# A change to a kernel

A Trainium2 kernel in Tile. Each change is traced through the code before it is run; then its result is given, and at the end why.

## The inputs

From the reference program:

~~~python
D_MODEL = 1024
BATCH = 1
SEQ = 256
DEPTH = 4
GRID_W = 64
CTX_LEN = 256
N_MIXERS = 4
N_GM = (DEPTH + 3) // 4
N_AT = (DEPTH + 2) // 4
N_HY = (DEPTH + 1) // 4
N_SSD = DEPTH // 4
NORM_EPS = 1e-6
FFN_HIDDEN = -(-8 * D_MODEL // (3 * 256)) * 256
GM_CHUNK = 128
GM_WIDTH = 2 * D_MODEL
GM_GROUPS = 8
AT_HEAD_DIM = 64
AT_Q_HEADS = D_MODEL // AT_HEAD_DIM
AT_KV_HEADS = 4
AT_Q_BLOCK = 128
ROPE_THETA = 10000.0
HY_ORDER = 2
HY_SHORT = 3
HY_BANDS = 16
HY_EMB = 1 + 2 * HY_BANDS
HY_FILT_W = 64
HY_FILT_OUT = 2 * (HY_ORDER - 1) * D_MODEL
HY_TARGET = 1e-2
HY_FAST_PCT = 0.3
HY_SLOW_PCT = 1.5
HY_MAX_DECAY = math.log(HY_TARGET) / HY_FAST_PCT
HY_MIN_DECAY = math.log(HY_TARGET) / HY_SLOW_PCT
SSD_INNER = 2 * D_MODEL
SSD_HEAD_DIM = 64
SSD_HEADS = SSD_INNER // SSD_HEAD_DIM
SSD_GROUPS = 4
SSD_STATE = 128
SSD_CONV = 3
SSD_CHUNK = 128
SSD_CONV_DIM = SSD_INNER + 2 * SSD_GROUPS * SSD_STATE
SSD_PROJ = SSD_INNER + SSD_CONV_DIM + 2 * SSD_HEADS
F32 = jnp.float32
~~~

The reference program's inputs, by name, type and shape:

~~~text
x: float32 [1, 256, 1024]
c: float32 [1, 1024]
ctx: float32 [1, 256, 1024]
c_ctx: float32 [1024]
norm1_g: float32 [4, 1024]
norm2_g: float32 [4, 1024]
mod_w: float32 [4, 1024, 6144]
mod_b: float32 [4, 6144]
ffn_w_in: float32 [4, 1024, 5632]
ffn_w_out: float32 [4, 2816, 1024]
final_g: float32 [1024]
gm_w_in: float32 [1, 1024, 4096]
gm_ln_g: float32 [1, 2048]
gm_ln_b: float32 [1, 2048]
gm_ws: float32 [1, 8, 128, 128]
gm_bs: float32 [1, 8, 128]
gm_w_out: float32 [1, 2048, 1024]
at_w_qkv: float32 [1, 1024, 1536]
at_q_g: float32 [1, 64]
at_k_g: float32 [1, 64]
at_w_out: float32 [1, 1024, 1024]
hy_w_in: float32 [1, 1024, 3072]
hy_conv_w: float32 [1, 3, 3072]
hy_conv_b: float32 [1, 3072]
hy_filt_w1: float32 [1, 33, 64]
hy_filt_b1: float32 [1, 64]
hy_filt_w2: float32 [1, 64, 64]
hy_filt_b2: float32 [1, 64]
hy_filt_w3: float32 [1, 64, 2048]
hy_filt_freq: float32 [1, 64]
hy_skip: float32 [1, 1024]
hy_w_out: float32 [1, 1024, 1024]
ssd_w_in: float32 [1, 1024, 5184]
ssd_conv_w: float32 [1, 3, 3072]
ssd_conv_b: float32 [1, 3072]
ssd_a_log: float32 [1, 2, 32]
ssd_dt_bias: float32 [1, 2, 32]
ssd_d_skip: float32 [1, 32]
ssd_norm_g: float32 [1, 2048]
ssd_w_out: float32 [1, 2048, 1024]
~~~

## The kernel

This version passes the check below. Parts that the changes do not touch are left out, as marked.

~~~python
import math
import numpy as np
import concourse.bass as bass
import concourse.tile as tile
from concourse import mybir
F32 = mybir.dt.float32
BF16 = mybir.dt.bfloat16
F32R = mybir.dt.float32r
I32 = mybir.dt.int32
AF = mybir.ActivationFunctionType
ALU = mybir.AluOpType
AX = mybir.AxisListType
P = 128
D = 1024
KT = D // P
SEQ = 256
CTX = 256
T = SEQ + CTX
DEPTH = 4
EPS = 1e-6
FFN = 2816
FT = FFN // P
GW = 2048
HEADS, KVH, HD = 16, 4, 64
SI = 2048
SG, SN, SH = 4, 128, 32
AHEAD = 100
class Trunk:
    def __init__(self, tc, I, stack):
        self.tc, self.nc, self.I = tc, tc.nc, I
        nc = self.nc
        E = stack.enter_context
        self.cp = E(tc.tile_pool(name="consts", bufs=1))
        self.xp = E(tc.tile_pool(name="xres", bufs=1))
        self.wp = E(tc.tile_pool(name="wring", bufs=3))
        self.mp_guard = tc.tile_pool(name="modw", bufs=3, side="right")
        self.mp = self.mp_guard.__enter__()
        self.hp = E(tc.tile_pool(name="hmod", bufs=1))
        self.tp = E(tc.tile_pool(name="tmp", bufs=2))
        self.pm = E(tc.tile_pool(name="pmm", bufs=8, space=bass.MemoryType.PSUM))
        self.modT, self.G = {}, {}
    def tmp(self, cols=T, dt=F32, tag="t", bufs=4):
        return self.tp.tile([P, cols], dt, tag=tag, bufs=bufs, name=tag)
    def psum(self):
        return self.pm.tile([P, 512], F32, tag="mm", name="mm")
    def load(self, name, shape, pool=None, tag=None):
        t = (pool or self.cp).tile(list(shape), F32, tag=tag or name, name=name)
        (self.nc.gpsimd if pool else self.nc.sync).dma_start(t, self.I[name])
        return t
    def setup(self):
        nc = self.nc
        self.ident = self.load("ident", [P, P])
        self.ones = self.cp.tile([P, P], F32, tag="ones", name="ones")
        nc.vector.memset(self.ones, 1.0)
        cs = self.load("cT", [P, KT, 2])
        self.cst = self.cp.tile([P, KT, 32], F32, tag="cst", name="cst")
        nc.vector.memset(self.cst, 0.0)
        nc.scalar.activation(self.cst[:, :, 0:2], cs, AF.Silu)
        self.cbc = self.mp.tile([P, 2, D], F32, tag="cbc", name="cbc", bufs=1)
        nc.sync.dma_start(self.cbc, self.I["cc"].partition_broadcast(P))
        nc.scalar.activation(self.cbc, self.cbc, AF.Silu)
        self.modb = self.load("modb", [P, DEPTH, 48, 2])
        self.ng = self.load("ng", [P, DEPTH, 2, KT, 2])
        self.fg = self.load("fg", [P, KT])
        self.x = []
        for k in range(KT):
            t = self.xp.tile([P, T], F32, tag=f"x{k}", name=f"x{k}")
            nc.sync.dma_start(t, self.I["xT"][k])
            self.x.append(t)
    def mod_tiles(self, i):
        if i not in self.modT:
            self.modT[i] = self.cp.tile([P, 48, 2], F32, tag="modT", name="modT", bufs=2)
            self.G[i] = self.cp.tile([P, 2, KT, 2], F32, tag="modG", name="modG", bufs=2)
        return self.modT[i], self.G[i]
    def mod_gain(self, i, n):
        m, g = self.mod_tiles(i)
        v = 32 if n else 8
        self.nc.vector.scalar_tensor_tensor(g[:, n], m[:, v:v + 8, :], 1.0, self.ng[:, i, n], ALU.add, ALU.mult)
    def mod_first(self, pool):
        nc = self.nc
        m, g = self.mod_tiles(0)
        ps = self.psum()
        for kt in range(KT):
            for h in range(2):
                w = pool.tile([P, 1024], F32, tag="wm0", name="wm0", bufs=16)
                nc.sync.dma_start(w, self.I["modw0"][kt, h])
                for jj in range(2):
                    j = 2 * h + jj
                    nc.tensor.matmul(ps[32 * j:32 * j + 32, :], self.cst[:, kt, :],
                                     w[:, jj * 512:(jj + 1) * 512], start=(kt == 0), stop=(kt == KT - 1))
        s = self.tmp(tag="t")
        nc.scalar.copy(s, ps)
        pt = self.psum()
        for b in range(4):
            nc.tensor.transpose(pt[:, b * P:(b + 1) * P], s[:, b * P:(b + 1) * P], self.ident)
        nc.vector.tensor_tensor(
            m[:, 0:16, :].rearrange("p (j b) v -> p j b v", j=4),
            pt.rearrange("p (b j v) -> p j b v", b=4, j=4)[:, :, :, 0:2],
            self.modb[:, 0, 0:16, :].rearrange("p (j b) v -> p j b v", j=4), ALU.add)
        self.mod_gain(0, 0)
    def mod(self, i, feats=range(48)):
        nc = self.nc
        m, g = self.mod_tiles(i)
        for f in feats:
            w = self.mp.tile([P, D], F32, tag="wmod", name="wmod", bufs=2)
            nc.sync.dma_start(w, self.I["modwT"][i, f])
            for v in range(2):
                u = self.mp.tile([P, D], BF16, tag="modu", name="modu", bufs=1)
                nc.vector.scalar_tensor_tensor(u, w, 1.0, self.cbc[:, v], ALU.mult, ALU.mult, accum_out=m[:, f, v:v + 1])
            if f % 8 == 7:
                s = slice(f - 7, f + 1)
                nc.vector.tensor_tensor(m[:, s], m[:, s], self.modb[:, i, s], ALU.add)
            if f in (15, 39):
                self.mod_gain(i, f // 32)
    def mod_done(self):
        self.mp_guard.__exit__(None, None, None)
    def vec(self, i, v):
        return self.modT[i][:, v * 8:(v + 1) * 8, :]
    def rsqrt(self, m):
        nc = self.nc
        n = m.shape[-1]
        y = self.tp.tile([P, 2, 8], F32, tag="rs", name="rs", bufs=6)
        t, q = y[:, 0, :n], y[:, 1, :n]
        nc.vector.tensor_scalar(t.bitcast(I32), m.bitcast(I32), 1, None, ALU.logical_shift_right)
        nc.vector.tensor_scalar(t.bitcast(I32), t.bitcast(I32), -1, 0x5F3759DF, ALU.mult, ALU.add)
        for _ in range(3):
            nc.vector.tensor_tensor(q, t, t, ALU.mult)
            nc.vector.scalar_tensor_tensor(q, m, -0.5, q, ALU.mult, ALU.mult)
            nc.vector.scalar_tensor_tensor(t, q, 1.5, t, ALU.add, ALU.mult)
        return t
    def rstd(self, tiles, n, count):
        nc = self.nc
        acc = self.tmp(tag="sqa", bufs=1)[:, :n]
        first = None
        for k, t in enumerate(tiles):
            sq = self.tmp(tag="sq", bufs=2)[:, :n]
            nc.scalar.activation(sq, t, AF.Square)
            if k == 0:
                first = sq
            else:
                nc.vector.tensor_tensor(acc, first if k == 1 else acc, sq, ALU.add)
        ps = self.psum()
        nt = n // P
        for t in range(nt):
            nc.tensor.matmul(ps[:, t:t + 1], acc[:, t * P:(t + 1) * P], self.ones[:, 0:1], start=True, stop=True)
        m = self.tp.tile([P, 8], F32, tag="ms", name="ms", bufs=2)[:, :nt]
        nc.vector.tensor_scalar(m, ps[:, :nt], 1.0 / count, EPS, ALU.mult, ALU.add)
        r = self.rsqrt(m)
        R = self.psum()
        dg = self.tmp(tag="dg", bufs=1)
        for t in range(nt):
            s = slice(t * P, (t + 1) * P)
            nc.vector.tensor_scalar(dg[:, s], self.ident, r[:, t:t + 1], None, ALU.mult)
            nc.tensor.matmul(R[:, s], self.ones, dg[:, s], start=True, stop=True)
        return R[:, :n]
    def normed(self, i, which, c0=0, c1=T):
        nc = self.nc
        R = self.rstd([x[:, c0:c1] for x in self.x], c1 - c0, D)
        sh = self.vec(i, 0 if which == 0 else 3)
        G = self.G[i][:, which]
        H = []
        for k in range(KT):
            hi = self.hp.tile([P, T], F32R, tag=f"hh{k}", name=f"hh{k}")
            lo = self.hp.tile([P, T], F32R, tag=f"hl{k}", name=f"hl{k}")
            t = self.tmp(tag="t")
            nc.vector.tensor_tensor(t[:, c0:c1], self.x[k][:, c0:c1], R, ALU.mult)
            for s in range(c0 // 256, c1 // 256):
                cs = slice(s * 256, s * 256 + 256)
                nc.vector.tensor_scalar(t[:, cs], t[:, cs], G[:, k, s:s + 1], sh[:, k, s:s + 1], ALU.mult, ALU.add)
            nc.scalar.copy(hi[:, c0:c1], t[:, c0:c1])
            (nc.gpsimd if k % 2 else nc.vector).tensor_tensor(lo[:, c0:c1], t[:, c0:c1], hi[:, c0:c1].bitcast(F32),
                                                              ALU.subtract)
            H.append((hi, lo))
        return H
    def split(self, hi, lo, src):
        self.nc.scalar.copy(hi, src)
        return self.nc.vector.tensor_tensor(lo, src, hi.bitcast(F32), ALU.subtract)
    def wpiece(self, ap, cols):
        nc = self.nc
        with self.tc.high_priority(AHEAD):
            raw = self.wp.tile([P, 1024], F32, tag="raw", name="raw")
            nc.sync.dma_start(raw[:, :cols], ap)
            hi = self.wp.tile([P, 1024], F32R, tag="whi", name="whi", bufs=2)
            lo = self.wp.tile([P, 1024], F32R, tag="wlo", name="wlo", bufs=2)
            self.split(hi[:, :cols], lo[:, :cols], raw[:, :cols])
        return hi, lo
    def mm3(self, out, sh, sl, mh, ml, start, stop):
        nc = self.nc
        nc.tensor.matmul(out, sh, mh, start=start, stop=False)
        nc.tensor.matmul(out, sh, ml, start=False, stop=False)
        nc.tensor.matmul(out, sl, mh, start=False, stop=stop)
    def gemm(self, w, nk, groups, rhs, n, evac, mts=2):
        kc = 1024 // (mts * P)
        for g in groups:
            ps = [self.psum() for _ in range(mts)]
            for k0 in range(0, nk, kc):
                kn = min(kc, nk - k0)
                hi, lo = self.wpiece(w[g][:, k0 * mts * P:(k0 + kn) * mts * P], kn * mts * P)
                R = [rhs(k0 + kk) for kk in range(kn)]
                for m in range(mts):
                    for kk in range(kn):
                        k = k0 + kk
                        c = (kk * mts + m) * P
                        rh, rl = R[kk]
                        self.mm3(ps[m][:, :n], hi[:, c:c + P], lo[:, c:c + P], rh, rl, k == 0, k == nk - 1)
            evac(g, [p[:, :n] for p in ps])
    def gemm_tok(self, w, nk, chunks, H, tts, evac):
        for c in chunks:
            ps = [self.psum() for _ in tts]
            for k0 in range(0, nk, 2):
                hi, lo = self.wpiece(w[c][:, k0 * 512:(k0 + 2) * 512], 1024)
                for n, tt in enumerate(tts):
                    for kk in range(2):
                        k = k0 + kk
                        hh, hl = H[k]
                        s = slice(tt * P, (tt + 1) * P)
                        self.mm3(ps[n], hh[:, s], hl[:, s], hi[:, kk * 512:(kk + 1) * 512],
                                 lo[:, kk * 512:(kk + 1) * 512], k == 0, k == nk - 1)
            evac(c, ps)
    def residual(self, i, v, c0, c1):
        nc = self.nc
        gate = self.vec(i, v)
        def evac(g, ps):
            for m in range(len(ps)):
                k = len(ps) * g + m
                for s in range(2):
                    a, b = max(c0, s * 256), min(c1, s * 256 + 256)
                    if a < b:
                        nc.vector.scalar_tensor_tensor(self.x[k][:, a:b], ps[m][:, a - c0:b - c0],
                                                       gate[:, k, s:s + 1], self.x[k][:, a:b], ALU.mult, ALU.add)
        return evac
    def gmlp(self, i):
        nc = self.nc
        GC, NG = 4, 8
        H = self.normed(i, 0)
        with self.tc.tile_pool(name="gmlp", bufs=1, reuse_waits="tile") as gp:
            ld = lambda name, shape: self.load(name, shape, pool=gp)
            wsT = ld("gm_wsT", [P, NG, P])
            lg = ld("gm_g", [P, 16])
            lb = ld("gm_b", [P, 16])
            bs = gp.tile([P, NG, P], F32, tag="bs", name="bs")
            nc.gpsimd.dma_start(bs, self.I["gm_bs"].partition_broadcast(P))
            rs = gp.tile([P, NG, P], F32, tag="rs", name="rs")
            for j in range(2):
                ps = self.psum()
                nc.tensor.matmul(ps, self.ones, wsT[:, 4 * j:4 * j + 4, :].rearrange("p a b -> p (a b)"),
                                 start=True, stop=True)
                nc.scalar.copy(rs[:, 4 * j:4 * j + 4, :].rearrange("p a b -> p (a b)"), ps)
            rest = list(range(16, 48))
            def mod_some(n, ins):
                with self.tc.issue_after(ins.ins):
                    self.mod(i, [rest.pop(0) for _ in range(min(n, len(rest)))])
            V = [gp.tile([P, GW], F32, tag=f"v{t}", name=f"v{t}") for t in range(4)]
            st = [gp.tile([P, 4, 6], F32, tag=f"st{t}", name=f"st{t}") for t in range(4)]
            def evac_v(c, ps):
                for t in range(4):
                    s = V[t][:, c * 512:(c + 1) * 512]
                    nc.scalar.activation(s, ps[t], AF.Gelu)
                    ins = nc.vector.bn_stats(st[t][:, c, :], s)
                mod_some(2, ins)
            self.gemm_tok(self.I["gm_wv"], KT, range(4), H, range(4), evac_v)
            for t in range(4):
                mv = gp.tile([P, 2], F32, tag="mv", name="mv", bufs=2)
                nc.vector.bn_aggr(mv, st[t])
                nc.vector.tensor_scalar(mv[:, 1:2], mv[:, 1:2], EPS, None, ALU.add)
                r = self.rsqrt(mv[:, 1:2])
                for c in range(4):
                    s = V[t][:, c * 512:(c + 1) * 512]
                    nc.vector.tensor_scalar(s, s, mv[:, 0:1], r, ALU.subtract, ALU.mult)
            Y = []
            U = {}
            def mix(c):
                g = c // 2
                ps = self.psum()
                for t in range(4):
                    nc.tensor.matmul(ps[:, t * P:(t + 1) * P], V[t][:, c * P:(c + 1) * P], wsT[:, g, :],
                                     start=True, stop=True)
                tb = gp.tile([P, P], F32, tag="tb", name="tb", bufs=2)
                nc.vector.scalar_tensor_tensor(tb, rs[:, g, :], lb[:, c:c + 1], bs[:, g, :], ALU.mult, ALU.add)
                y = U.pop(c)
                m = self.tmp(tag="t")
                for t in range(4):
                    s = slice(t * P, (t + 1) * P)
                    nc.vector.scalar_tensor_tensor(m[:, s], ps[:, s], lg[:, c:c + 1], tb, ALU.mult, ALU.add)
                Y.append(y)
                return nc.vector.tensor_tensor(y, y, m, ALU.mult)
            def ysplit(k):
                hi = gp.tile([P, T], F32R, tag="yh", name="yh", bufs=3)
                lo = gp.tile([P, T], F32R, tag="yl", name="yl", bufs=3)
                mod_some(1, self.split(hi, lo, Y[k]))
                return hi, lo
            def evac_u(g, ps):
                for m in range(2):
                    c = 2 * g + m
                    U[c] = gp.tile([P, T], F32, tag=f"u{c}", name=f"u{c}")
                    nc.scalar.activation(U[c], ps[m], AF.Gelu)
                if g >= 2:
                    mix(2 * g - 4)
                    mod_some(2, mix(2 * g - 3))
            self.gemm(self.I["gm_wu"], KT, range(8), lambda k: H[k], T, evac_u)
            for c in range(12, 16):
                mix(c)
            self.gemm(self.I["gm_wo"], 16, range(2), ysplit, T, self.residual(i, 2, 0, T), mts=4)
    def attn(self, i):
        nc = self.nc
        H = self.normed(i, 0)
        with self.tc.tile_pool(name="attn", bufs=1, reuse_waits="tile") as ap:
            A = lambda shape, tag, dt=F32, bufs=1: ap.tile(shape, dt, tag=tag, name=tag, bufs=bufs)
            rope = self.load("rope", [P, 2, 2, 32], pool=ap)
            gains, tabs = [], []
            for n in ("at_qg", "at_kg"):
                gt = A([P, 2, 32], "g" + n)
                nc.gpsimd.dma_start(gt, self.I[n].partition_broadcast(P))
                gains.append(gt)
                tt = []
                for t in range(2):
                    c, s = A([P, 2, 32], f"c{n}{t}"), A([P, 2, 32], f"s{n}{t}")
                    nc.vector.tensor_tensor(c, gt, rope[:, 0, t:t + 1, :].to_broadcast([P, 2, 32]), ALU.mult)
                    nc.vector.scalar_tensor_tensor(s[:, 0], gt[:, 1], -1.0, rope[:, 1, t], ALU.mult, ALU.mult)
                    nc.vector.tensor_tensor(s[:, 1], gt[:, 0], rope[:, 1, t], ALU.mult)
                    tt.append((c, s))
                tabs.append(tt)
            qT = [(A([P, T], f"qh{j}", F32R), A([P, T], f"ql{j}", F32R)) for j in range(8)]
            kT = [(A([P, T], f"kh{j}", F32R), A([P, T], f"kl{j}", F32R)) for j in range(KVH)]
            V = [(A([P, KVH, 2, HD], f"vh{t}", F32R), A([P, KVH, 2, HD], f"vl{t}", F32R)) for t in range(4)]
            qs = [A([P, HEADS], f"qs{t}") for t in range(4)]
            def inv_rms(ps, nh):
                sq = self.tmp(tag="sq", bufs=2)[:, :nh * HD]
                nc.scalar.activation(sq, ps, AF.Square)
                m = A([P, 8], "ir", bufs=3)[:, :nh]
                nc.vector.tensor_reduce(m, sq.rearrange("p (h d) -> p h d", h=nh), AX.X, ALU.add)
                nc.vector.tensor_scalar(m, m, 1.0 / HD, EPS, ALU.mult, ALU.add)
                return self.rsqrt(m)
            def rotate(out, ps, which, t, nh):
                o = out.rearrange("p (h a d) -> p h a d", h=nh, a=2)
                x = ps.rearrange("p (h a d) -> p h a d", h=nh, a=2)
                if t < 2:
                    b = gains[which].rearrange("p (h a) d -> p h a d", h=1).to_broadcast([P, nh, 2, 32])
                    nc.vector.tensor_tensor(o, x, b, ALU.mult)
                    return
                c, s = tabs[which][t - 2]
                u = self.tmp(tag="t")[:, :nh * HD]
                w = u.rearrange("p (h a d) -> p h a d", h=nh, a=2)
                nc.vector.tensor_tensor(o, x, c.rearrange("p (h a) d -> p h a d", h=1).to_broadcast([P, nh, 2, 32]),
                                        ALU.mult)
                for a in range(2):
                    nc.vector.tensor_tensor(w[:, :, a, :], x[:, :, 1 - a, :],
                                            s[:, a:a + 1, :].to_broadcast([P, nh, 32]), ALU.mult)
                nc.gpsimd.tensor_tensor(out, out, u, ALU.add)
            def evac(c, ps):
                for t in range(4):
                    cols = slice(t * P, (t + 1) * P)
                    if c < 2:
                        nc.vector.tensor_scalar(qs[t][:, 8 * c:8 * c + 8], inv_rms(ps[t], 8), HD ** -0.5, None, ALU.mult)
                        q = self.tmp(tag="t")
                        rotate(q, ps[t], 0, t, 8)
                        pt = self.psum()
                        for j in range(4):
                            nc.tensor.transpose(pt[:, j * P:(j + 1) * P], q[:, j * P:(j + 1) * P], self.ident)
                        for j in range(4):
                            h, l = qT[4 * c + j]
                            self.split(h[:, cols], l[:, cols], pt[:, j * P:(j + 1) * P])
                    else:
                        kf = self.tmp(tag="t")[:, :256]
                        ir = inv_rms(ps[t][:, :256], KVH)
                        rotate(kf, ps[t][:, :256], 1, t, KVH)
                        kd = self.tmp(tag="t")
                        kd4 = kd.rearrange("p (h a d) -> p h a d", h=KVH, a=2)
                        irb = ir.rearrange("p (h d) -> p h d", d=1).to_broadcast([P, KVH, HD])
                        for a in range(2):
                            nc.vector.tensor_tensor(kd4[:, :, a, :], kf.rearrange("p (h d) -> p h d", h=KVH), irb, ALU.mult)
                        pt = self.psum()
                        for j in range(KVH):
                            nc.tensor.transpose(pt[:, j * P:(j + 1) * P], kd[:, j * P:(j + 1) * P], self.ident)
                        for j in range(KVH):
                            h, l = kT[j]
                            self.split(h[:, cols], l[:, cols], pt[:, j * P:(j + 1) * P])
                        vv = ps[t][:, 256:].rearrange("p (h a d) -> p h a d", h=KVH, a=1).to_broadcast([P, KVH, 2, HD])
                        h, l = V[t]
                        self.split(h, l, vv)
            self.gemm_tok(self.I["at_w"], KT, [2, 0, 1], H, range(4), evac)
            O = []
            def softmax(ps, scale, n):
                m = A([P, 4], "sm", bufs=6)
                nc.vector.tensor_reduce(m[:, 0:1], ps, AX.X, ALU.max)
                nc.vector.scalar_tensor_tensor(m[:, 1:2], m[:, 0:1], -1.0, scale, ALU.mult, ALU.mult)
                p = A([P, T], "p", bufs=4)[:, :n]
                nc.scalar.activation(p, ps, AF.Exp, bias=m[:, 1:2], scale=scale, accum_out=m[:, 2:3])
                nc.vector.reciprocal(m[:, 3:4], m[:, 2:3])
                nc.gpsimd.tensor_scalar(p, p, m[:, 3:4], None, ALU.mult)
                return p
            def turn(parts):
                pt = self.psum()
                for j, b in enumerate(parts):
                    nc.tensor.transpose(pt[:, j * P:(j + 1) * P], b, self.ident)
                h, l = A([P, T], "pth", F32R, 4), A([P, T], "ptl", F32R, 4)
                self.split(h, l, pt)
                return h, l
            def scores(h):
                r = slice(64 * (h % 2), 64 * (h % 2) + 64)
                qh, ql = qT[h // 2]
                kh, kl = kT[h // 4]
                out = []
                pc = self.psum()
                for t in range(4):
                    q = slice(t * P, (t + 1) * P)
                    n = 256 if t < 2 else 512
                    ps = pc[:, t * 256:(t + 1) * 256] if t < 2 else self.psum()
                    self.mm3(ps, qh[r, q], ql[r, q], kh[r, :n], kl[r, :n], True, True)
                    out.append(softmax(ps, qs[t][:, h:h + 1], n))
                return out
            def attend(h, p, o):
                r = slice(64 * (h % 2), 64 * (h % 2) + 64)
                b = lambda t, k: p[t][:, k * P:(k + 1) * P]
                kv = h // 4
                ps = self.psum()
                for q0, nk, ts in ((0, 2, (0, 1)), (256, 4, (2, 3))):
                    for k0 in range(0, nk, 2):
                        th, tl = turn([b(t, k) for k in (k0, k0 + 1) for t in ts])
                        for k in (k0, k0 + 1):
                            s = slice((k - k0) * 256, (k - k0) * 256 + 256)
                            vh, vl = [v[:, kv].rearrange("p a d -> p (a d)") for v in V[k]]
                            self.mm3(ps[:, q0:q0 + 256], vh, vl, th[:, s], tl[:, s], k == 0, k == nk - 1)
                self.split(o[0][r], o[1][r], ps[r])
            prev = None
            for h in range(HEADS + 1):
                cur = scores(h) if h < HEADS else None
                if prev is not None:
                    if (h - 1) % 2 == 0:
                        j = (h - 1) // 2
                        O.append((self.hp.tile([P, T], F32R, tag=f"hh{j}", name=f"oh{j}"),
                                  self.hp.tile([P, T], F32R, tag=f"hl{j}", name=f"ol{j}")))
# ... lines 433 to 435 left out
    def dwconv(self, out, ps, w, b, streams):
        nc = self.nc
        nc.scalar.activation(out, ps, AF.Identity, bias=b, scale=w[:, 1:2])
        o = out.rearrange("p (s t) -> p s t", s=streams)
        x = ps.rearrange("p (s t) -> p s t", s=streams)
        nc.vector.scalar_tensor_tensor(o[:, :, 1:], x[:, :, :255], w[:, 0:1], o[:, :, 1:], ALU.mult, ALU.add)
        nc.vector.scalar_tensor_tensor(o[:, :, :255], x[:, :, 1:], w[:, 2:3], o[:, :, :255], ALU.mult, ALU.add)
    def sine(self, out, ps, bias, freq, pool):
        nc = self.nc
        a = pool.tile([64, SEQ], F32, tag="sa", name="sa")
        k = pool.tile([64, SEQ], F32, tag="sk", name="sk")
        nc.vector.tensor_scalar(a, ps, bias, freq, ALU.add, ALU.mult)
        nc.vector.tensor_scalar(k, a, 1.0 / (2.0 * math.pi), 12582912.0, ALU.mult, ALU.add)
        nc.vector.tensor_scalar(k, k, -12582912.0, None, ALU.add)
        nc.vector.scalar_tensor_tensor(a, k, -6.28125, a, ALU.mult, ALU.add)
        nc.vector.scalar_tensor_tensor(a, k, -(2.0 * math.pi - 6.28125), a, ALU.mult, ALU.add)
        nc.vector.tensor_scalar(a, a, 3.1415925, -3.1415925, ALU.min, ALU.max)
        nc.scalar.activation(out, a, AF.Sin)
    def hyena(self, i):
        nc = self.nc
        I = self.I
        tc = self.tc
        with tc.tile_pool(name="hyA", bufs=1, reuse_waits="tile") as pa:
            cw = self.load("hy_cw", [P, 24, 3], pool=pa)
            cb = self.load("hy_cb", [P, 24], pool=pa)
            F = [pa.tile([P, 2, 512], F32R, tag=f"F{e}", name=f"F{e}") for e in "hl"]
            G = [pa.tile([P, 4, 256], F32R, tag=f"G{e}", name=f"G{e}") for e in "hl"]
            for M, name in ((F, "hy_F"), (G, "hy_G")):
                raw = self.wp.tile([P, 1024], F32, tag="raw", name="raw")
                nc.sync.dma_start(raw, I[name])
                self.split(M[0].rearrange("p a b -> p (a b)"), M[1].rearrange("p a b -> p (a b)"), raw)
            Kc = [[pa.tile([P, D], F32, tag=f"K{c}{f}", name=f"K{c}{f}") for f in range(2)] for c in range(2)]
            def dft(ps, c, f, src):
                s = slice((2 * c + f) * P, (2 * c + f + 1) * P)
                for tt in range(2):
                    self.mm3(ps, F[0][:, tt, s], F[1][:, tt, s], src[tt][0], src[tt][1], tt == 0, tt == 1)
            with tc.tile_pool(name="hyF", bufs=1, reuse_waits="tile") as pf:
                ft = pf.tile([33, SEQ], F32, tag="ft", name="ft")
                w1 = pf.tile([33, 64], F32, tag="w1", name="w1")
                w2 = pf.tile([64, 64], F32, tag="w2", name="w2")
                w3 = pf.tile([64, 2 * D], F32, tag="w3", name="w3")
                fv = pf.tile([64, 3], F32, tag="fv", name="fv")
                for t, n in ((ft, "hy_ft"), (w1, "hy_w1"), (w2, "hy_w2"), (w3, "hy_w3"), (fv, "hy_fv")):
                    nc.gpsimd.dma_start(t, I[n])
                dec = self.load("hy_dec", [P, 2, D], pool=pf)
                sk = pf.tile([1, D], F32, tag="sk_", name="sk_")
                nc.gpsimd.dma_start(sk, I["hy_sk"])
                h1 = pf.tile([64, SEQ], F32, tag="h1", name="h1")
                h2 = pf.tile([64, SEQ], F32, tag="h2", name="h2")
                ps = self.psum()
                nc.tensor.matmul(ps[:64, :SEQ], w1, ft, start=True, stop=True)
                self.sine(h1, ps[:64, :SEQ], fv[:, 0:1], fv[:, 2:3], pf)
                ps = self.psum()
                nc.tensor.matmul(ps[:64, :SEQ], w2, h1, start=True, stop=True)
                self.sine(h2, ps[:64, :SEQ], fv[:, 1:2], fv[:, 2:3], pf)
                for c in range(2):
                    cc = slice(c * 512, c * 512 + 512)
                    taps = []
                    for tt in range(2):
                        kk = []
                        for d in range(2):
                            ps = self.psum()
                            nc.tensor.matmul(ps, h2[:, tt * P:(tt + 1) * P], w3[:, d * D + c * 512:d * D + c * 512 + 512],
                                             start=True, stop=True)
                            k = pf.tile([P, 512], F32, tag=f"k{d}", name=f"k{d}")
                            nc.vector.tensor_tensor(k, ps, dec[:, tt, cc], ALU.mult)
                            if tt == 0 and d == 0:
                                nc.vector.tensor_tensor(k[0:1, :], k[0:1, :], sk[:, cc], ALU.add)
                            if tt == 0 and d == 1:
                                nc.vector.memset(k[0:1, :], 0.0)
                            kk.append(k)
                        two = []
                        for n, op in enumerate((ALU.add, ALU.subtract)):
                            ks = self.tmp(tag="t")
                            nc.vector.tensor_tensor(ks, kk[0], kk[1], op)
                            hl = [pf.tile([P, 512], F32R, tag=f"ks{n}{tt}{e}", name=f"ks{n}{tt}{e}") for e in "hl"]
                            self.split(hl[0], hl[1], ks)
                            two.append(hl)
                        taps.append(two)
# ... lines 515 to 519 left out
            H = self.normed(i, 0)
            with tc.tile_pool(name="hyB", bufs=1, reuse_waits="tile") as pb:
                B = lambda tag, dt=F32, bufs=1: pb.tile([P, T], dt, tag=tag, name=tag, bufs=bufs)
                U = {}
                Y = [B(f"y{k}") for k in range(KT)]
                rhs = lambda k: H[k]
                def evac_u(g, ps):
                    c = self.tmp(tag="t")
                    U[g] = B("u", bufs=5)
                    self.dwconv(c, ps[0], cw[:, 8 + g], cb[:, 8 + g:9 + g], 2)
                    self.dwconv(U[g], ps[1], cw[:, 16 + g], cb[:, 16 + g:17 + g], 2)
                    nc.gpsimd.tensor_tensor(U[g], U[g], c, ALU.mult)
                def conv(cc):
# ... lines 533 to 535 left out
                    for s in range(2):
# ... lines 537 to 545 left out
                        Z = [None] * 4
# ... lines 547 to 565 left out
                def evac_0(g, ps):
                    for m in range(2):
                        k = 2 * g + m
                        c = self.tmp(tag="t")
                        self.dwconv(c, ps[m], cw[:, k], cb[:, k:k + 1], 2)
                        nc.gpsimd.tensor_tensor(Y[k], Y[k], c, ALU.mult)
# ... lines 572 to 576 left out
                Z = []
                for k in range(KT):
                    hl = (self.hp.tile([P, T], F32R, tag=f"hh{k}", name=f"zh{k}"),
                          self.hp.tile([P, T], F32R, tag=f"hl{k}", name=f"zl{k}"))
# ... lines 581 to 587 left out
        nc.scalar.activation(e, e, AF.Exp, scale=-1.0)
# ... lines 589 to 598 left out
    def ssd(self, i):
        nc, I, tc = self.nc, self.I, self.tc
        NX = SI // P
        H = self.normed(i, 0)
        full = lambda k: H[k]
        lat = lambda k: (H[k][0][:, CTX:], H[k][1][:, CTX:])
        with tc.tile_pool(name="ssd", bufs=1, reuse_waits="tile") as sp, \
                tc.tile_pool(name="ssdD", bufs=1, space=bass.MemoryType.DRAM) as dp:
            A = lambda shape, tag, bufs=1, dt=F32: sp.tile(shape, dt, tag=tag, name=tag, bufs=bufs)
# ... lines 608 to 620 left out
            rows = dp.tile([64, SEQ], F32, name="rows")
# ... lines 622 to 657 left out
            BF = [A([P, T], f"bf{g}") for g in range(SG)]
            BT = [A([P, SG * SN], f"bt{t}") for t in range(4)]
            CF = [A([P, SEQ], f"cf{g}") for g in range(SG)]
            def conv_silu(out, ps, j, streams):
                c = self.tmp(tag="t")[:, :256 * streams]
                self.dwconv(c, ps, cw[:, j], cb[:, j:j + 1], streams)
                nc.scalar.activation(out, c, AF.Silu)
            def evac_b(g, ps):
                for m in range(2):
                    conv_silu(BF[2 * g + m], ps[m], 16 + 2 * g + m, 2)
                if g == 1:
                    for t in range(4):
                        pt = self.psum()
                        for j in range(SG):
                            nc.tensor.transpose(pt[:, j * P:(j + 1) * P], BF[j][:, t * P:(t + 1) * P], self.ident)
                        nc.scalar.copy(BT[t], pt)
            def evac_c(g, ps):
                for m in range(2):
                    conv_silu(CF[2 * g + m], ps[m], 20 + 2 * g + m, 1)
            XF, ZF, YN = {}, {}, {}
            XT = [A([P, 4, 512], "xt", bufs=2) for _ in range(SG)]
# ... lines 679 to 692 left out
            def evac_z(g, ps):
                for m in range(2):
                    ZF[2 * g + m] = A([P, SEQ], "zf", bufs=5)
                    nc.scalar.activation(ZF[2 * g + m], ps[m], AF.Silu)
            def per_head(ap, n):
                return ap.rearrange("p (h d) -> p h d", d=1).to_broadcast([P, 8, n])
            def heads(ap):
                return ap.rearrange("p (h d) -> p h d", h=8)
            hsl = lambda g: [slice(32 * d + 8 * g, 32 * d + 8 * g + 8) for d in range(2)]
            def weights(g):
                M = []
# ... lines 704 to 727 left out
            def scan(g, M):
                hs = hsl(g)
                xt = [XT[g][:, t] for t in range(4)]
                def state(ps, d, ts):
                    for n, t in enumerate(ts):
                        xw = A([P, 512], "xw", bufs=2)
                        nc.gpsimd.tensor_tensor(heads(xw), heads(xt[t]), per_head(wst[:, t, hs[d]], HD), ALU.mult)
                        nc.tensor.matmul(ps, BT[t][:, g * SN:(g + 1) * SN], xw, start=(n == 0), stop=(n == len(ts) - 1))
# ... lines 736 to 774 left out
                R = self.rstd(ys, SEQ, 512)
# ... lines 776 to 782 left out
            for g in range(SG):
                M = weights(g)
# ... lines 785 to 787 left out
            Y = []
            for k in range(KT):
                h = self.hp.tile([P, 2, SEQ], F32R, tag=f"hh{k}", name=f"yh{k}")
                l = self.hp.tile([P, 2, SEQ], F32R, tag=f"hl{k}", name=f"yl{k}")
# ... lines 792 to 795 left out
    def final(self, out):
        nc = self.nc
        R = self.rstd([x[:, CTX:] for x in self.x], SEQ, D)
        for k in range(KT):
            y = self.tmp(tag="t")[:, :SEQ]
            nc.vector.scalar_tensor_tensor(y, self.x[k][:, CTX:], self.fg[:, k:k + 1], R, ALU.mult, ALU.mult)
            nc.sync.dma_start(out[k], y)
    def ffn(self, i, c0=0, c1=T):
# ... lines 804 to 806 left out
        H = self.normed(i, 1, c0, c1)
        with self.tc.tile_pool(name=f"ffn{i}", bufs=1, reuse_waits="tile") as ap:
            A = []
            def evac(g, ps):
                sg = self.tmp(tag="t")[:, :n]
                nc.scalar.activation(sg, ps[0], AF.Silu)
                ins = nc.vector.tensor_tensor(sg, ps[1], sg, ALU.mult)
                with self.tc.issue_after(ins.ins):
                    self.mod(i + 1, [rest.pop(0) for _ in range(min(3, len(rest)))])
                hi = ap.tile([P, n], F32R, tag=f"ah{g}", name=f"ah{g}")
                lo = ap.tile([P, n], F32R, tag=f"al{g}", name=f"al{g}")
                self.split(hi, lo, sg)
                A.append((hi, lo))
            self.gemm(self.I["ffn_in"][i], KT, range(FT), lambda k: (H[k][0][:, c0:c1], H[k][1][:, c0:c1]), n, evac)
            self.gemm(self.I["ffn_out"][i], FT, range(4), lambda k: A[k], n, self.residual(i, 5, c0, c1))
def feat_layout(w, cols):
    k = w.shape[0] // P
    out = []
    for c in cols:
        out.append(w[:, c].reshape(k, P, len(c)).transpose(1, 0, 2).reshape(P, -1))
    return np.ascontiguousarray(np.stack(out))
def rope_tables():
    f = np.float32
    t = np.arange(SEQ)
    inv = f(10000.0) ** (-np.arange(16, dtype=f) / f(16))
    ang = np.concatenate([(t // 64).astype(f)[:, None] * inv, (t % 64).astype(f)[:, None] * inv], -1)
    cs = np.stack([np.cos(ang), np.sin(ang)], 0).astype(f)
    return np.ascontiguousarray(cs.reshape(2, 2, P, 32).transpose(2, 0, 1, 3))
def hyena_tables():
# ... lines 836 to 839 left out
    F = fw.reshape(2, P, 512).transpose(1, 0, 2).reshape(P, 1024).astype(f)
    G = (fw.T / 256.0).reshape(4, P, 256).transpose(1, 0, 2).reshape(P, 1024).astype(f)
# ... lines 842 to 851 left out
def host(inp):
    g = lambda n: np.asarray(inp[n])
    A = {}
# ... lines 855 to 913 left out
def trunk(tc, I, stages):
    from contextlib import ExitStack
    with ExitStack() as stack:
        K = Trunk(tc, I, stack)
        K.setup()
        stages(K)
def whole(K, out):
    with K.tc.tile_pool(name="start", bufs=1, reuse_waits="tile") as pool:
        K.mod_first(pool)
    for i, mixer in enumerate((K.gmlp, K.attn, K.hyena, K.ssd)):
        if i == DEPTH - 1:
            K.mod_done()
        mixer(i)
        K.ffn(i, CTX if i == DEPTH - 1 else 0)
    K.final(out)
def kernel(**inputs):
# ... lines 930 to 933 left out
    I = {n: nc.dram_tensor(f"in_{n}", a.shape, mybir.dt.from_np(a.dtype), kind="ExternalInput").ap()
         for n, a in arrays.items()}
    out = nc.dram_tensor("out_0_dram", (KT, P, SEQ), F32, kind="ExternalOutput").ap()
# ... lines 937 to 942 left out
~~~

## The check

Each version is built for the chip and then run in the instruction-level simulator with its race detector on. The run must end, and the outputs must be finite and agree with the reference within bounds. A version can fail by a data race, a semaphore race, a deadlock, NaN or inf, wrong values, a read of memory that it has not written, or a refusal by the build. The simulator fills memory that was never written with NaN and refuses most reads of bytes that still belong to an earlier tile. Tile gives a tile its slot at its first write; tiles of one tag take their slots in the order in which the code first writes them, while other ready work may be reordered; a deadlock over slots is found when the kernel is built. The race detector takes semaphore waits and drains, with what follows from them, as order. Queue order serves between TensorE's matmuls and transposes, except in the row-tile case below; on another engine it does not order a compute instruction's write after an earlier compute instruction's read, whatever the distance. It also counts as data races, when nothing orders them, two engines on one PSUM bank and 32-partition quadrant, reads included; two matmuls from different row tiles of one tiling mode into one bank and quadrant; and two Pool instructions in which different Q7 cores both read or both write the same 16 partitions, the cores being counted from each operand's start partition. A wait on an engine's compute instruction covers its earlier compute instructions. Most reads of SBUF or PSUM bytes last written under another tensor's name are refused, padding included.

## Change 1, to the kernel above

~~~diff
--- before.py
+++ after.py
@@ -119,7 +119,7 @@
     def rsqrt(self, m):
         nc = self.nc
         n = m.shape[-1]
-        y = self.tp.tile([P, 2, 8], F32, tag="rs", name="rs", bufs=6)
+        y = self.tp.tile([P, 2, 32], F32, tag="rs", name="rs", bufs=4)
         t, q = y[:, 0, :n], y[:, 1, :n]
         nc.vector.tensor_scalar(t.bitcast(I32), m.bitcast(I32), 1, None, ALU.logical_shift_right)
         nc.vector.tensor_scalar(t.bitcast(I32), t.bitcast(I32), -1, 0x5F3759DF, ALU.mult, ALU.add)
@@ -257,7 +257,7 @@
                     s = V[t][:, c * 512:(c + 1) * 512]
                     nc.scalar.activation(s, ps[t], AF.Gelu)
                     ins = nc.vector.bn_stats(st[t][:, c, :], s)
-                mod_some(2, ins)
+                mod_some(5, ins)
             self.gemm_tok(self.I["gm_wv"], KT, range(4), H, range(4), evac_v)
             for t in range(4):
                 mv = gp.tile([P, 2], F32, tag="mv", name="mv", bufs=2)
@@ -296,7 +296,7 @@
                     nc.scalar.activation(U[c], ps[m], AF.Gelu)
                 if g >= 2:
                     mix(2 * g - 4)
-                    mod_some(2, mix(2 * g - 3))
+                    mod_some(1, mix(2 * g - 3))
             self.gemm(self.I["gm_wu"], KT, range(8), lambda k: H[k], T, evac_u)
             for c in range(12, 16):
                 mix(c)
@@ -320,17 +320,14 @@
                     nc.vector.tensor_tensor(s[:, 1], gt[:, 0], rope[:, 1, t], ALU.mult)
                     tt.append((c, s))
                 tabs.append(tt)
-            qT = [(A([P, T], f"qh{j}", F32R), A([P, T], f"ql{j}", F32R)) for j in range(8)]
+            qT = [A([P, 4, T], f"q{j}", F32R) for j in range(4)]
             kT = [(A([P, T], f"kh{j}", F32R), A([P, T], f"kl{j}", F32R)) for j in range(KVH)]
             V = [(A([P, KVH, 2, HD], f"vh{t}", F32R), A([P, KVH, 2, HD], f"vl{t}", F32R)) for t in range(4)]
-            qs = [A([P, HEADS], f"qs{t}") for t in range(4)]
-            def inv_rms(ps, nh):
+            qs = A([P, 2, 8, 4], "qs")
+            def sums(m, ps, nh):
                 sq = self.tmp(tag="sq", bufs=2)[:, :nh * HD]
                 nc.scalar.activation(sq, ps, AF.Square)
-                m = A([P, 8], "ir", bufs=3)[:, :nh]
                 nc.vector.tensor_reduce(m, sq.rearrange("p (h d) -> p h d", h=nh), AX.X, ALU.add)
-                nc.vector.tensor_scalar(m, m, 1.0 / HD, EPS, ALU.mult, ALU.add)
-                return self.rsqrt(m)
             def rotate(out, ps, which, t, nh):
                 o = out.rearrange("p (h a d) -> p h a d", h=nh, a=2)
                 x = ps.rearrange("p (h a d) -> p h a d", h=nh, a=2)
@@ -346,49 +343,50 @@
                 for a in range(2):
                     nc.vector.tensor_tensor(w[:, :, a, :], x[:, :, 1 - a, :],
                                             s[:, a:a + 1, :].to_broadcast([P, nh, 32]), ALU.mult)
-                nc.gpsimd.tensor_tensor(out, out, u, ALU.add)
+                nc.vector.tensor_tensor(out, out, u, ALU.add)
             def evac(c, ps):
+                nh = 8 if c < 2 else KVH
+                m = A([P, nh, 4], "m4", bufs=2)
+                rot = []
                 for t in range(4):
-                    cols = slice(t * P, (t + 1) * P)
-                    if c < 2:
-                        nc.vector.tensor_scalar(qs[t][:, 8 * c:8 * c + 8], inv_rms(ps[t], 8), HD ** -0.5, None, ALU.mult)
-                        q = self.tmp(tag="t")
-                        rotate(q, ps[t], 0, t, 8)
+                    p = ps[t][:, :nh * HD]
+                    sums(m[:, :, t], p, nh)
+                    rot.append(self.tmp(tag="t")[:, :nh * HD])
+                    rotate(rot[t], p, 0 if c < 2 else 1, t, nh)
+                    if c == 2:
+                        vv = ps[t][:, 256:].rearrange("p (h a d) -> p h a d", h=KVH, a=1).to_broadcast([P, KVH, 2, HD])
+                        self.split(V[t][0], V[t][1], vv)
+                    else:
+                        cols = slice(t * P, (t + 1) * P)
                         pt = self.psum()
                         for j in range(4):
-                            nc.tensor.transpose(pt[:, j * P:(j + 1) * P], q[:, j * P:(j + 1) * P], self.ident)
-                        for j in range(4):
-                            h, l = qT[4 * c + j]
-                            self.split(h[:, cols], l[:, cols], pt[:, j * P:(j + 1) * P])
-                    else:
-                        kf = self.tmp(tag="t")[:, :256]
-                        ir = inv_rms(ps[t][:, :256], KVH)
-                        rotate(kf, ps[t][:, :256], 1, t, KVH)
-                        kd = self.tmp(tag="t")
-                        kd4 = kd.rearrange("p (h a d) -> p h a d", h=KVH, a=2)
-                        irb = ir.rearrange("p (h d) -> p h d", d=1).to_broadcast([P, KVH, HD])
-                        for a in range(2):
-                            nc.vector.tensor_tensor(kd4[:, :, a, :], kf.rearrange("p (h d) -> p h d", h=KVH), irb, ALU.mult)
-                        pt = self.psum()
-                        for j in range(KVH):
-                            nc.tensor.transpose(pt[:, j * P:(j + 1) * P], kd[:, j * P:(j + 1) * P], self.ident)
-                        for j in range(KVH):
-                            h, l = kT[j]
-                            self.split(h[:, cols], l[:, cols], pt[:, j * P:(j + 1) * P])
-                        vv = ps[t][:, 256:].rearrange("p (h a d) -> p h a d", h=KVH, a=1).to_broadcast([P, KVH, 2, HD])
-                        h, l = V[t]
-                        self.split(h, l, vv)
+                            nc.tensor.transpose(pt[:, j * P:(j + 1) * P], rot[t][:, j * P:(j + 1) * P], self.ident)
+                        p4 = pt.rearrange("p (h t) -> p h t", h=4)
+                        for o in range(2):
+                            u, w = slice(64 * o, 64 * o + 64), slice(64 - 64 * o, 128 - 64 * o)
+                            q = qT[2 * c + o][:, :, cols]
+                            nc.scalar.copy(q[u], p4[u])
+                            nc.vector.tensor_tensor(q[w], p4[u], q[u].bitcast(F32), ALU.subtract)
+                nc.vector.tensor_scalar(m, m, 1.0 / HD, EPS, ALU.mult, ALU.add)
+                r = self.rsqrt(m.rearrange("p h t -> p (h t)")).rearrange("p (h t) -> p h t", t=4)
+                if c < 2:
+                    nc.vector.tensor_scalar(qs[:, c], r, HD ** -0.5, None, ALU.mult)
+                    return
+                for t in range(4):
+                    kd = self.tmp(tag="t")
+                    kd4 = kd.rearrange("p (h a d) -> p h a d", h=KVH, a=2)
+                    irb = r[:, :, t:t + 1].to_broadcast([P, KVH, HD])
+                    for a in range(2):
+                        nc.vector.tensor_tensor(kd4[:, :, a, :], rot[t].rearrange("p (h d) -> p h d", h=KVH), irb, ALU.mult)
+                    pt = self.psum()
+                    cols = slice(t * P, (t + 1) * P)
+                    for j in range(KVH):
+                        nc.tensor.transpose(pt[:, j * P:(j + 1) * P], kd[:, j * P:(j + 1) * P], self.ident)
+                    for j in range(KVH):
+                        h, l = kT[j]
+                        self.split(h[:, cols], l[:, cols], pt[:, j * P:(j + 1) * P])
             self.gemm_tok(self.I["at_w"], KT, [2, 0, 1], H, range(4), evac)
             O = []
-            def softmax(ps, scale, n):
-                m = A([P, 4], "sm", bufs=6)
-                nc.vector.tensor_reduce(m[:, 0:1], ps, AX.X, ALU.max)
-                nc.vector.scalar_tensor_tensor(m[:, 1:2], m[:, 0:1], -1.0, scale, ALU.mult, ALU.mult)
-                p = A([P, T], "p", bufs=4)[:, :n]
-                nc.scalar.activation(p, ps, AF.Exp, bias=m[:, 1:2], scale=scale, accum_out=m[:, 2:3])
-                nc.vector.reciprocal(m[:, 3:4], m[:, 2:3])
-                nc.gpsimd.tensor_scalar(p, p, m[:, 3:4], None, ALU.mult)
-                return p
             def turn(parts):
                 pt = self.psum()
                 for j, b in enumerate(parts):
@@ -397,17 +395,36 @@
                 self.split(h, l, pt)
                 return h, l
             def scores(h):
-                r = slice(64 * (h % 2), 64 * (h % 2) + 64)
-                qh, ql = qT[h // 2]
+                q = qT[2 * (h // 8) + h % 2][:, h % 8 // 2]
                 kh, kl = kT[h // 4]
-                out = []
+                sc = qs[:, h // 8, h % 8]
+                m = A([P, 4, 4], "sm", bufs=4)
+                ps = []
                 pc = self.psum()
                 for t in range(4):
-                    q = slice(t * P, (t + 1) * P)
+                    qq = q[:, t * P:(t + 1) * P]
                     n = 256 if t < 2 else 512
-                    ps = pc[:, t * 256:(t + 1) * 256] if t < 2 else self.psum()
-                    self.mm3(ps, qh[r, q], ql[r, q], kh[r, :n], kl[r, :n], True, True)
-                    out.append(softmax(ps, qs[t][:, h:h + 1], n))
+                    p = pc[:, t * 256:(t + 1) * 256] if t < 2 else self.psum()
+                    nc.tensor.matmul(p, qq, kh[:, :n], start=True, stop=False)
+                    nc.tensor.matmul(p, qq, kl[:, :n], start=False, stop=True)
+                    ps.append(p)
+                nc.vector.tensor_reduce(m[:, 0, 0:2], pc.rearrange("p (t k) -> p t k", t=2), AX.X, ALU.max)
+                for t in (2, 3):
+                    nc.vector.tensor_reduce(m[:, 0, t:t + 1], ps[t], AX.X, ALU.max)
+                nc.vector.scalar_tensor_tensor(m[:, 1], m[:, 0], -1.0, sc, ALU.mult, ALU.mult)
+                out = []
+                for t in range(4):
+                    n = 256 if t < 2 else 512
+                    p = A([P, n], f"p{n}", bufs=4)
+                    nc.scalar.activation(p, ps[t], AF.Exp, bias=m[:, 1, t:t + 1], scale=sc[:, t:t + 1],
+                                         accum_out=m[:, 2, t:t + 1])
+                    out.append(p)
+                nc.vector.reciprocal(m[:, 3], m[:, 2])
+                for t in range(4):
+                    if t == 3:
+                        nc.scalar.mul(out[t], out[t], m[:, 3, t:t + 1])
+                    else:
+                        nc.vector.tensor_scalar(out[t], out[t], m[:, 3, t:t + 1], None, ALU.mult)
                 return out
             def attend(h, p, o):
                 r = slice(64 * (h % 2), 64 * (h % 2) + 64)
~~~

### Trace

1. The hunks, in order.
 - `rsqrt`: tile "rs" goes from `[P, 2, 8]` with 6 slots to `[P, 2, 32]` with 4.
 - `evac_v`: `mod_some(2, ins)` becomes 5.
 - `evac_u`: `mod_some(2, ...)` becomes 1.
 - `qT`: sixteen `[P, T]` tiles become four `[P, 4, T]`. `qs` becomes one `[P, 2, 8, 4]`. `inv_rms` becomes `sums`, and tag "ir" goes.
 - `rotate`: the closing add moves from Pool to VectorE.
 - `evac`: new tag "m4". The four `rot` tiles come from tmp tag "t". Queries are stored hi in one half and lo in the other.
 - `softmax` is removed.
 - `scores`: one K=128 product pair replaces `mm3`. "sm" becomes `[P, 4, 4]` with 4 slots. Tags "p256" and "p512", 4 slots each, replace "p". Normalising is on VectorE and ScalarE.

2. "rs" width. Does every caller fit? `rstd` passes at most 4 columns, gmlp 1, attn 32 or 16. `y[:, 0, :n]` with n=32 fills the row. With 4 slots, each printed caller consumes its result before asking for many more. This closes.

3. Modulation counts. `rest` holds 32 features, 16 to 47. `evac_v` runs 4 times: 20 popped. `evac_u` pops for g=2..7: 6 more, 26 in all. `ysplit` pops one per call over 2 groups × 16 k, so the last 6 leave in the first calls, and later calls pop nothing. The gate `vec(0, 2)` is features 16..23, finished within `evac_v`. Feature 39 calls `mod_gain(i, 1)`, also needed only by the ffn. This closes.

4. Query layout. For chunk c, transpose block j holds heads 8c+2j on partitions 0..63 and 8c+2j+1 on 64..127. For o=0, hi goes to 0..63 and lo to 64..127; for o=1 the halves swap. Reader: h=0 gives tile 0, block 0; h=5 gives tile 1, block 2; h=15 gives tile 3, block 3 (8+6+1=15). These match. `kd4` writes the same key on both halves, so `q` against `kh` gives hi·kh + lo·kh, and `kl` adds the rest. All 128 partitions are written.

5. Is `tensor_tensor(q[w], p4[u], q[u]...)` legal? It has one PSUM input and one SBUF input, both starting at the same partition, and an output starting 64 away. The Trainium skill's vector page describes outputs starting in another quadrant as merely held; its hang condition needs two SBUF inputs. This closes.

6. Statistics. `m[:, :, t]` is `[P, nh]`, matching the reduction over d. `r` becomes `[P, nh, 4]`, and `qs[:, c]` is `[P, 8, 4]`. In `scores`, `sc` is `[P, 4]`, m rows 0 to 3 are written before they are read, and `pc` reduces as two blocks of 256. In `pc`, the second group's start clears the bits of the bank, but the first group is already finished. Values agree.

7. Slots of tag "t" in `evac`. `tmp` gives 4. Chunk order is `[2, 0, 1]`, so c=2 is first. Can all of its tiles be held?
 - t=0: `rot[0]`, slot 0. t=1: `rot[1]`, slot 1. For t<2, `rotate` returns before `u`.
 - t=2: `rot[2]` takes slot 2, `u` takes slot 3 and is released after `tensor_tensor(out, out, u, ALU.add)`.
 - t=3: `rot[3]` takes slot 3, then `u` needs a fifth.
 For c=2 each `rot[t]` is next read by `nc.vector.tensor_tensor(kd4[:, :, a, :], rot[t]...` after the loop. Its `kd` is also tag "t" and is written after `u` in code order. So `u` waits for `rot[0]`, which waits for the `kd` write, which waits for a slot behind `u`. Even without `u`, four live `rot` tiles leave none for `kd`. For c<2 the transposes free each tile inside the loop, so only c=2 is stuck. A slot cycle exists on every schedule.

8. SBUF space in attn, since "p" grew. Bytes per partition, from printed shapes.
 - consts: 512+512+64+1024+1536+512+32+768+256 = 5216.
 - xres 16384; wring 7×4096 = 28672; modw (open until layer 3) 8192+8192+2048 = 18432; hmod 16×2048 = 32768.
 - tmp after: 8192+2048+4096+2048+64+1024 = 17472 (before, with rs 384: 16832).
 - Outside attn: 118944 after, 118304 before.
 - attn before: tables 3072, q 32768, k 16384, V 16384, qs 256, ir 96, sm 96, p 8192, pth and ptl 16384 = 93632. Total 211936.
 - attn after: tables 3072, q 32768, k 16384, V 16384, qs 256, m4 256, sm 256, p256 4096, p512 8192, pth and ptl 16384 = 98048. Total 216992.
 The Trainium skill's SBUF page gives 224 KiB active less 16 KiB descriptor scratch, about 208 KiB, or 212992. The passing kernel had 1056 bytes to spare; the new one is 4000 bytes over. The growth is 4096 for the split of "p", 640 for "rs" and 320 for the small tags. Does a pool close in time to help? `modw` exits only at `i == DEPTH - 1`, and the gmlp and ffn pools are closed already and not counted. Nothing printed gives the 4000 bytes back.

9. Remaining places. PSUM: `scores` takes three banks, `evac` four plus one, within 8. `nc.scalar.mul` with a `[P, 1]` factor is an SBUF operation of the scale form. Moving the add and the multiplies off Pool removes cross-engine waits, but Tile makes new ones from the accesses. No wait was written by hand. The lines left out of `attn` (433 to 435) do not bear on either finding; those of `kernel` are left out as well.

10. Weighing. Two faults stand, both met while building: the attn pool does not fit by 4000 bytes, and tag "t" cycles at chunk 2, t=3. The pool has to be placed at its full size before its first tiles (rope, gains, tables) are written, while the slot cycle is reached only later, inside the first `evac`. Lack of space is therefore expected first. The remaining doubt is whether the builder reports the slot cycle before the size, or whether the usable limit is slightly above 208 KiB; then the deadlock would show. A pass is hardly possible. The forecast is a refusal for lack of SBUF space.

Verdict before the run: the build refuses it (chance of passing: 2 in 100).

### Result

The version was refused by the build.

~~~text
ValueError: Not enough space for pool "attn" with 95.75 kb per partition, max_allocated=0 in MemoryType.SB. There was 91.6875 kb per partition left
  Pool allocated at kernel.py:307
  line 955, in kernel: trunk(tc, I, lambda K: whole(K, out))
  line 933, in trunk: with ExitStack() as stack:
~~~

## Trying a fix

Step 8 found this: its 98048 bytes for the "attn" pool are the message's 95.75 kb, and 91.6875 kb is 93888 bytes, a shortage of 4160 instead of the step's 4000. The slot cycle of step 7 lies behind it and is mended too.

~~~diff
--- before.py
+++ after.py
@@ -120,5 +120,5 @@
         nc = self.nc
         n = m.shape[-1]
-        y = self.tp.tile([P, 2, 32], F32, tag="rs", name="rs", bufs=4)
+        y = self.tp.tile([P, 2, 32], F32, tag="rs", name="rs", bufs=2)
         t, q = y[:, 0, :n], y[:, 1, :n]
         nc.vector.tensor_scalar(t.bitcast(I32), m.bitcast(I32), 1, None, ALU.logical_shift_right)
@@ -352,5 +352,5 @@
                     p = ps[t][:, :nh * HD]
                     sums(m[:, :, t], p, nh)
-                    rot.append(self.tmp(tag="t")[:, :nh * HD])
+                    rot.append(A([P, 256], "p256", bufs=4) if c == 2 else self.tmp(tag="t"))
                     rotate(rot[t], p, 0 if c < 2 else 1, t, nh)
                     if c == 2:
@@ -416,5 +416,5 @@
                 for t in range(4):
                     n = 256 if t < 2 else 512
-                    p = A([P, n], f"p{n}", bufs=4)
+                    p = A([P, n], f"p{n}", bufs=4 if t < 2 else 2)
                     nc.scalar.activation(p, ps[t], AF.Exp, bias=m[:, 1, t:t + 1], scale=sc[:, t:t + 1],
                                          accum_out=m[:, 2, t:t + 1])
~~~

The pool falls by 4096 bytes to 93952 and "rs" by 512, leaving 94400, so 448 are spare. Key tiles use the four "p256" slots, leaving tag "t" to `u` and `kd`. Two "p512" slots hold one head, as four "p" slots did; `attend` of the previous head frees them. Each printed caller consumes its "rs" before the next. Risks are the partly printed hyena pools, with "rs" still 128 bytes above the original, and the untried query writes and `nc.scalar.mul`. Chance of passing: 80 in 100.

The patched version passed the check.

The run confirms that the pools fit and that no slot cycle is left; it was not run on a chip. The patch cures both faults for the check. It gives up the second pair of "p512" slots and two of the "rs" slots the change asked for. That `attend` frees the "p512" slots rests on a call in left-out lines. By the byte count, "sm" at 2 slots could replace the "rs" cut, with 64 bytes spare; that was not run.

## Why change 1 failed

Every SBUF pool that is open at one time has to fit into one partition's bytes, each tag costing slots × its largest tile, padded to 32 bytes; the build enforces it. Before the change the pool took 93728 of 94528 bytes, so 800 were spare, and the change adds 4960: 4096 from splitting "p", 224 from the small tags inside the pool and 640 from "rs" outside it.

The second fault has its own rule: tiles of one tag take slots in code order, so a slot may not wait for a use that itself needs a later slot of that tag. Before the change each key tile was read inside its own pass of the loop over t, so tag "t" never had to hold four of them.

On a chip. The build refuses this version, so no program exists and nothing reaches a chip.

The trace in hindsight. Step 8 decided it; its total for the pool is exact. Several of its other figures are false: "4000 bytes over", which step 10 repeats, is 4160, and, with the old 16-byte "sm" slots padded to 32, the old pool of 93632 is 93728, the 320 for the small tags is 224, and "1056 bytes to spare" is 800. The printed tiles sum to 160 bytes less than the message implies for the rest; nothing printed shows where those lie. Step 10's reason for space being met before the slot cycle was a guess; the message shows that space was reported first. Step 7's cycle on tag "t" in chunk 2 follows from the code but no run reached it. The patched version does not have it: its `rot` line takes the chunk 2 tiles from "p256", which leaves tag "t" to `u` and `kd`, and it built. Step 9 names the left-out lines of `attn` and `kernel`; the verdict did not need them.

To carry over. When a change adds, splits or widens an SBUF tag, or gives it more slots, add up slots × padded bytes for every SBUF pool open at the same time and compare the growth with what the passing kernel had spare.
